# A change to a kernel

A Trainium2 kernel in raw Bass. Each change is traced through the code before it is run; then its result is given, and at the end why.

## The inputs

From the reference program:

~~~python
D_MODEL = 1024
BATCH = 1
SEQ = 1024
DEPTH = 1
DEC_BATCH = 8
DEC_SEQ = 1
PAST_LEN = 8192
PAGE_SIZE = 128
N_META = 16
LN_EPS = 1e-5
GLA_HEADS = 4
GLA_DK = (D_MODEL // 2) // GLA_HEADS
GLA_DV = D_MODEL // GLA_HEADS
GLA_RANK = 16
GLA_TAU = 16.0
GLA_CHUNK = 64
HEAD_DIM = 64
ATT_HEADS = D_MODEL // HEAD_DIM
ATT_KV_HEADS = 4
GQA_GROUP = ATT_HEADS // ATT_KV_HEADS
WINDOW = 128
ATT_BLOCK = 128
REL_BUCKETS = 32
REL_MAX_DIST = 128
N_GROUPS = 4
EXPERTS_PER_GROUP = 8
N_EXPERTS = N_GROUPS * EXPERTS_PER_GROUP
TOP_K = 2
D_EXPERT = D_MODEL // 2
MOE_BLOCK = 128
ALPHA = (2.0 * DEPTH) ** 0.25
BETA = (8.0 * DEPTH) ** -0.25
PROJ_SIZES = (GLA_HEADS * GLA_DK, GLA_HEADS * GLA_DK, GLA_HEADS * GLA_DV, GLA_HEADS * GLA_DV, GLA_RANK,
              ATT_HEADS * HEAD_DIM, ATT_KV_HEADS * HEAD_DIM, ATT_KV_HEADS * HEAD_DIM, D_MODEL, D_MODEL)
PROJ_WIDTH = sum(PROJ_SIZES)
kernel_name = "hybrid_gla_swa_sink_hmoe_step"
~~~

The reference program's inputs, by name, type and shape:

~~~text
x_prompt: float32 [1, 1024, 1024]
x_sample: float32 [8, 1, 1024]
state_gla: float32 [1, 8, 4, 128, 256]
cache_swa_k: float32 [1, 8, 128, 4, 64]
cache_swa_v: float32 [1, 8, 128, 4, 64]
meta_tokens: float32 [16, 1024]
ln_emb_g: float32 [1024]
ln_emb_b: float32 [1024]
rel_bias: float32 [32, 16]
w_in: float32 [1, 1024, 6672]
gk_up: float32 [1, 16, 512]
gk_bias: float32 [1, 512]
gla_norm_g: float32 [1, 256]
sinks: float32 [1, 16]
w_out: float32 [1, 1024, 1024]
ln1_g: float32 [1, 1024]
ln1_b: float32 [1, 1024]
w_router_group: float32 [1, 1024, 4]
b_router_group: float32 [1, 4]
w_router_expert: float32 [1, 1024, 32]
b_router_expert: float32 [1, 32]
w_gate: float32 [1, 32, 1024, 512]
w_up: float32 [1, 32, 1024, 512]
w_down: float32 [1, 32, 512, 1024]
ln2_g: float32 [1, 1024]
ln2_b: float32 [1, 1024]
~~~

## The kernel

This version passes the check below. Parts that the changes do not touch are left out, as marked.

~~~python
from contextlib import ExitStack
import concourse.bass as bass
from concourse import mybir
F32 = mybir.dt.float32
F32R = mybir.dt.float32r
I32 = mybir.dt.int32
U32 = mybir.dt.uint32
ACT = mybir.ActivationFunctionType
ALU = mybir.AluOpType
X = mybir.AxisListType.X
ds = bass.ds
P = 128
D = 1024
KC = D // P
META = 16
NB = 9
NS = 8
PAD0 = P - META
G = 4
DK, DV, RANK, HD, HPG = 128, 256, 16, 64, 4
# ... lines 21 to 33 left out
WIDE = 4
# ... lines 35 to 38 left out
def upto(n):
    return n + 1 + CREDIT
def build(nc, A, R):
# ... lines 42 to 52 left out
    mg_dram = nc.dram_tensor("mg_dram", (NB, P, D), F32).ap()
    h1_dram = nc.dram_tensor("h1_dram", (NB * P, D), F32).ap()
    brow_dram = nc.dram_tensor("brow_dram", (HEADS, P * LROW), F32).ap()
    stash_dram = nc.dram_tensor("stash_dram", (NS, G, 3, DV), F32).ap()
# ... lines 57 to 60 left out
    both = ctx
    PS = ctx.enter_context(nc.psum_tensor("PS", [P, 8, 512], F32))
    ident = sb(both, "ident", [P, P])
# ... lines 64 to 71 left out
    asq = sb(both, "asq", [P, G, 2, NS])
# ... lines 73 to 166 left out
    wo_hi = sb(sC, "wo_hi", [P, KC, D], F32R)
    wo_lo = sb(sC, "wo_lo", [P, KC, D], F32R)
# ... lines 169 to 172 left out
    mg = [sb(sC, f"mg{s}", [P, D]) for s in range(2)]
# ... lines 174 to 177 left out
    aqo = sb(sS, "aqo", [HD, G, 2, NS])
# ... lines 179 to 183 left out
    gath = sb(sS, "gath", [NS, G, 3, DV])
# ... lines 185 to 190 left out
    oT = sb(sS, "oT", [HD, HPG, G, NS])
    oS, oQ = (k[:].rearrange("t (g c) k -> t g (c k)", g=G) for k in km)
# ... lines 193 to 195 left out
    mT_hi = [sb(sC, f"mT_hi{s}", [P, D], F32R) for s in range(2)]
    mT_lo = [sb(sC, f"mT_lo{s}", [P, D], F32R) for s in range(2)]
# ... lines 198 to 234 left out
    raw = sb(sE, "raw", [P, 6, 2048])
    st = raw[:, 0:4].rearrange("p g (n e) -> p g n e", n=NS)
# ... lines 237 to 254 left out
    c_rin = sem("c_rin")
# ... lines 256 to 268 left out
    t_T = ssem("t_T")
    t_hi = ssem("t_hi")
    t_lo = ssem("t_lo")
# ... lines 272 to 283 left out
    w_raw = [sem(f"w_raw{j}") for j in range(6)]
    b_hi = ssem("b_hi")
    b_lo = ssem("b_lo")
# ... lines 287 to 289 left out
    b_gg = ssem("b_gg")
# ... lines 291 to 297 left out
    b_va = ssem("b_va")
# ... lines 299 to 308 left out
    b_vrc = ssem("b_vrc")
    b_eg = ssem("b_eg")
    b_bs = ssem("b_bs")
# ... lines 312 to 318 left out
    b_pc = ssem("b_pc")
    b_pd = ssem("b_pd")
# ... lines 321 to 333 left out
    b_oa = ssem("b_oa")
# ... lines 335 to 338 left out
    b_stg = sem("b_stg")
    b_fin = ssem("b_fin")
    b_kT = ssem("b_kT")
    b_ko = ssem("b_ko")
    b_gout = sem("b_gout")
    act_s, dve_s, pool_s = sem("act_s"), sem("dve_s"), sem("pool_s")
# ... lines 345 to 352 stand in the diff
    s_shift = sem("s_shift")
    s_new = sem("s_new")
    s_win = sem("s_win")
    s_out = sem("s_out")
    o_small = sem("o_small")
    h_in = [sem(f"h_in{s}") for s in range(2)]
# ... lines 359 to 381 left out
    BF = lambda t: t.bitcast(F32)
# ... lines 383 to 392 left out
    def use(b, s):
        return b // 2 if isinstance(b, int) else (b - s) // 2
# ... lines 395 to 432 left out
        last = u - 5 if u < 8 else u - 3
# ... lines 434 to 448 left out
    def stash_done(eng, g):
        eng.wait_ge(b_std, 48 * (g + 1))
        eng.wait_ge(b_stg, g + 1)
    def stageB_done(eng):
        eng.wait_ge(b_gout, 48 * G)
        stash_done(eng, G - 1)
        eng.wait_ge(b_mg, upto(G * NB - 1))
        for s in range(2):
            eng.wait_ge(b_mo[s], 16 * (1 + G * NB // 2))
# ... lines 458 to 464 left out
    def _(sp):
# ... lines 466 to 470 left out
        def x_load(b):
            sp.wait_ge(n_xn, upto(b - 2))
            sp.dma_start(x_t[b % 2][:], A["x_prompt"][0, (b - 1) * P:b * P, :]).then_inc(e_x[b % 2], 16)
# ... lines 474 to 477 left out
        sp.dma_start(x_t[0][0:NS, :], A["x_sample"].rearrange("n o d -> (n o) d")).then_inc(e_x[0], 16)
        sp.dma_start(x_t[0][PAD0:P, :], A["meta_tokens"]).then_inc(e_x[0], 16)
        sp.dma_start(x_t[1][:], A["x_prompt"][0, 0:P, :]).then_inc(e_x[1], 16)
        sp.dma_start(lne_g[:], A["ln_emb_g"].rearrange("(o n) -> o n", o=1).to_broadcast([P, D])).then_inc(c_in, 16)
        sp.dma_start(lne_b[:], A["ln_emb_b"].rearrange("(o n) -> o n", o=1).to_broadcast([P, D])).then_inc(c_in, 16)
# ... lines 483 to 486 left out
        sp.dma_start(gkup[:], A["gk_up"][0]).then_inc(b_gk, 16)
        sp.dma_start(gkb[:], A["gk_bias"][0].rearrange("(g p) -> p g", p=P), allow_slow_non_contiguous=True).then_inc(b_gk, 16)
        sp.dma_start(relb[:], A["rel_bias"]).then_inc(c_rin, 16)
        sp.dma_start(onehot[:], A["onehot"]).then_inc(c_rin, 16)
# ... lines 491 to 510 left out
        def wide_load(g, j):
            c = (IN_V, IN_R, IN_GA, IN_GB)[j] + g * DV
            p = WIDE * g + j
            if p >= 2:
                sp.wait_ge(b_lo, upto(p - 2))
            sp.dma_start(braw[:, j % 2], w_in[:, :, c:c + DV]).then_inc(w_raw[j], 16)
        for r in (6, 7, 8):
            raw_load(r)
        for b in range(NB):
            sp.wait_ge(t_hi, upto(b))
            sp.wait_ge(e_lo, upto(b))
            for i, t in enumerate((xa_hi, xa_lo)):
                sp.dma_start(hl_dram[b, i].rearrange("p (k n) -> p k n", k=KC),
                             BF(t[:, b // 3, :, (b % 3) * P:(b % 3 + 1) * P])).then_inc(e_hl, 16)
# ... lines 525 to 533 left out
        sp.dma_start(R["swa_k_sample"][0, :, 0:WIN - 1], A["cache_swa_k"][0, :, 1:WIN]).then_inc(s_shift, 16)
        raw_load(15)
        raw_load(16)
        sp.dma_start(R["swa_v_sample"][0, :, 0:WIN - 1], A["cache_swa_v"][0, :, 1:WIN]).then_inc(s_shift, 16)
# ... lines 538 to 544 left out
        def nd_load(g, b, s, n):
            if not (isinstance(n, int) and n < 2):
                for done in (b_sc, b_qq, b_ax, b_mn, b_vt):
                    wait_apart(sp, done, upto(n - 2))
            if b == 2:
                sp.wait_ge(b_stg, g + 1)
            sp.dma_start(nd[s][:].rearrange("p c n -> p (c n)"), nd_dram[g, b]).then_inc(b_nd[s], 16)
        def ka_load(g, b, s, n):
            if n:
                sp.wait_ge(b_sc, upto(n - 1))
            if g:
# ... lines 556 to 561 stand in the diff
        nd_load(0, 0, 0, 0)
        nd_load(0, 1, 1, 1)
        ka_load(0, 0, 0, 0)
        sp.dma_start(sink[:], A["sinks"][0:1, :].to_broadcast([P, HEADS])).then_inc(b_gn, 16)
        sp.dma_start(gn[:], A["gla_norm_g"][0:1, :].to_broadcast([P, DV])).then_inc(b_gn, 16)
        bias_loads(0)
        for g in range(G):
            n0 = g * NB
            for b in range(1, NB):
                s = (g + b) % 2
                if b > 1:
                    nd_load(g, b, s, n0 + b)
                ka_load(g, b, s, n0 + b)
                if g + 1 < G and b in (1, 7):
# ... lines 576 to 581 stand in the diff
                sp.wait_ge(b_bv, upto(2 * g + 1))
# ... lines 583 to 611 stand in the diff
        sp.wait_ge(s_new, 32)
        sp.wait_ge(s_shift, 32)
        for n in range(NS):
            sp.dma_start(Kw[:, n], R["swa_k_sample"][0, n]).then_inc(s_win, 16)
        sp.dma_start(Vw[:], R["swa_v_sample"][0].rearrange("n j g d -> j n g d")).then_inc(s_win, 16)
        for h in range(HPG):
            sp.dma_start(sbias[32 * h:32 * h + 32, :],
                         bass.AP(tensor=brow_dram.tensor, offset=brow_dram.offset + h * P * LROW + WIN,
                                 ap=[[HPG * P * LROW, G], [0, NS], [1, WIN]])).then_inc(b_gn, 16)
# ... lines 621 to 628 stand in the diff
        sp.dma_start(wr[:, :, 4:], A["w_router_expert"][0].rearrange("(k p) n -> p k n", p=P)).then_inc(o_small, 16)
        sp.dma_start(br[:, 0:4], A["b_router_group"][0:1, :].to_broadcast([P, 4])).then_inc(o_small, 16)
        sp.dma_start(br[:, 4:], A["b_router_expert"][0:1, :].to_broadcast([P, NE])).then_inc(o_small, 16)
        for a in range(2):
            sp.dma_start(obuf_dram[(NE + a * NB) * P:(NE + (a + 1) * NB) * P, :],
# ... lines 634 to 645 stand in the diff
            if not (isinstance(b, int) and b < 2):
# ... lines 647 to 652 stand in the diff
        def o_step(b, s):
            mg_load(b + 2, s)
            h1_store(b - 1, 1 - s)
            h_load(b + 1, 1 - s)
        def m_load(t, e, j):
            src = A[("w_gate", "w_up", "w_down")[j // 2]][0]
            kc, half = (KC, j % 2) if j < 4 else (DE // P, j % 2)
# ... lines 660 to 667 stand in the diff
            o_step(2 * i + 2, 0)
        h1_store(6, 0)
        h_load(8, 0)
        sp.wait_ge(s_out, 16 * (G + 2))
# ... lines 672 to 709 left out
        def f_store(b, s):
            sp.wait_ge(n_h, upto(2 * NB + b))
            if b == 0:
                sp.dma_start(R["y_sample"].rearrange("n o d -> (n o) d"), ya[0:NS, 0]).then_inc(h_out[0], 16)
            else:
                sp.dma_start(R["y_prompt"][0, ds((b - 1) * P, P), :], ya[:, b]).then_inc(h_out[s], 16)
        sp.dma_start(ln2_g[:], A["ln2_g"][0:1, :].to_broadcast([P, D])).then_inc(f_small, 16)
        sp.dma_start(ln2_b[:], A["ln2_b"][0:1, :].to_broadcast([P, D])).then_inc(f_small, 16)
# ... lines 718 to 723 left out
        sp.wait_ge(s_out, 16 * (G + 2))
        sp.wait_ge(b_gout, 16 * 3 * G)
    @block.gpsimd
    def _(pool):
# ... lines 728 to 751 left out
        def hT_load(b, s, n):
            if not (isinstance(n, int) and n < 2):
                wait_apart(pool, b_gg, upto(n - 2))
            for i in range(2):
                pool.dma_start(hT_hl[s][:, i], hl_dram[ds(b, 1), i].rearrange("o p n -> p (o n)")).then_inc(b_hp[s], 16)
        for g in range(G):
            n0 = g * NB
            def step(n, b, s, uses, first):
                if not (isinstance(n, int) and n == G * NB - 1):
                    hT_load((b + 1) % NB if isinstance(b, int) else b + 1, 1 - s, n + 1)
                if first:
                    pool.wait_ge(b_bi, 16 * HPG * (g + 1))
                    pool.wait_ge(b_bs, upto(n0 - 1))
                    pool.tensor_copy(bias[:, 1], bias[:, 0]).then_inc(b_bv, 1)
                    pool.wait_ge(b_bv, upto(2 * g))
                    pool.memset(bias[:, 1, :, 0:PAD0], NEG).then_inc(b_bv, 1)
                    pool.wait_ge(b_gn, 32)
                if first:
                    pool.wait_ge(b_va, upto(n))
                    pool.wait_ge(b_nd[s], 16 * (uses + 1))
                    pool.wait_ge(b_kd, 32 * (n + 1))
                    pool.tensor_copy(asq[:, g], nd[s][:, 2:4, 0:NS])
                    pool.tensor_copy(ska[:, g], ka[s][0:HD, 0:NS])
                    pool.tensor_copy(sva[:, g], va[s][0:NS, :]).then_inc(b_stg, 1)
                wait_apart(pool, b_rr, upto(n))
                if first:
                    pool.wait_ge(b_rg, upto(n - 1))
                pool.tensor_tensor(rr[:], rr[:], gn[:], ALU.mult).then_inc(b_rg, 1)
                if first:
                    pool.wait_ge(b_rg, upto(n))
                    pool.wait_ge(b_vrc, upto(n))
                    for j, t in enumerate((vr[0:NS, 0:DV], rr[0:NS, :], Rt[0:NS, 1, :])):
                        pool.dma_start(stash_dram[:, g, j], t).then_inc(b_std, 16)
                wait_apart(pool, b_oa, upto(n))
                pool.tensor_tensor(oa[:], oa[:], Rt[:, 1], ALU.mult).then_inc(b_ob, 1)
                wait_apart(pool, b_ob, upto(n))
                wait_apart(pool, b_mo[s], 16 * (1 + uses))
                pool.tensor_tensor(mgo[s][:], yg[:], oa[:], ALU.add).then_inc(b_mg, 1)
                wait_apart(pool, b_mg, upto(n))
                pool.dma_start(mg_dram[ds(b, 1), :, g * DV:(g + 1) * DV].rearrange("o p n -> p (o n)"),
                               mgo[s][:]).then_inc(b_mo[s], 16)
            s0_, s1_ = g % 2, 1 - g % 2
            step(n0, 0, s0_, n0 // 2, True)
            with pool.Fori(0, 3) as i:
                step(n0 + 1 + 2 * i, 2 * i + 1, s1_, (n0 + 1) // 2 + i, False)
                step(n0 + 2 + 2 * i, 2 * i + 2, s0_, (n0 + 2) // 2 + i, False)
            step(n0 + 7, 7, s1_, (n0 + 7) // 2, False)
            step(n0 + 8, 8, s0_, (n0 + 8) // 2, False)
            pool.wait_ge(b_fin, upto(g))
            pool.dma_start(R["gla_state_prompt"][0, 0, g], Sf[:]).then_inc(b_gout, 16)
# ... lines 802 to 808 stand in the diff
        pool.iota(etab[:, 0:NE], [[1, NE]], base=0, channel_multiplier=0).then_inc(pool_s, 1)
        pool.memset(qm[:], 0.0).then_inc(s_qm, 1)
        pool.wait_ge(o_small, 96)
# ... lines 812 to 819 left out
        def gather(t, s, free):
            if free:
                pool.wait_ge(t_T, upto(2 * NB + t - 2))
# ... lines 823 to 834 left out
        last = 2 * iters + 1
# ... lines 836 to 850 left out
    def _(act):
# ... lines 852 to 857 left out
        def first(b, s):
# ... lines 859 to 862 left out
            act.wait_ge(t_T, upto(b - 2))
            if b >= 2:
                act.wait_ge(h_out[s], stored(0, s, use(b, s)))
            act.activation(hn[s][:], x_t[s][:], ACT.Identity, bias=st0[s][:, 14:15], scale=st0[s][:, 15:16]).then_inc(n_xn, 1)
        def high(r):
# ... lines 868 to 870 left out
            act.copy(chunk(r)[0][:], nraw[r % 3][:]).then_inc(n_whi, 1)
        def e_hT(b):
            act.wait_ge(t_T, upto(b))
            act.copy(xa_hi[:, b // 3, :, (b % 3) * P:(b % 3 + 1) * P],
                     PS[:, 6 * (b % 2):6 * (b % 2) + 2].rearrange("p a (c n) -> p (a c) n", n=P)).then_inc(t_hi, 1)
        def evacuate(*unit):
# ... lines 877 to 879 left out
            if kind == "lr":
                act.copy(lrT[:, tc * T3:(tc + 1) * T3], PS[0:RANK, 3 + m % 3, 0:T3]).then_inc(n_ev, 1)
# ... lines 882 to 887 left out
            else:
                act.copy(ev[k % 3][:], PS[:, 3 + m % 3, 0:T3]).then_inc(n_ev, 1)
# ... lines 890 to 892 left out
        def wide(g, j):
            act.wait_ge(w_raw[j], 16 * (g + 1))
            h = 2 * g + j // 2
            if h >= 3:
                act.wait_ge(b_gg if h % 2 == 0 else b_vr, upto((h - 3) // 2 * NB + 8))
            act.copy(w_hi[half_slot(g, j)][:, :, j % 2 * DV:(j % 2 + 1) * DV], braw[:, j % 2]).then_inc(b_hi, 1)
# ... lines 899 to 947 left out
        for u in range(5, 20):
# ... lines 949 to 952 left out
            if u in (7, 9, 11, 13):
                wide(0, (u - 7) // 2)
# ... lines 955 to 964 left out
        def gate_out(n, first):
# ... lines 966 to 970 left out
                act.activation(gse[:, n // NB], g16[:, 0:NS], ACT.Exp, scale=1.0 / TAU)
# ... lines 972 to 977 stand in the diff
            n0 = g * NB
            def step(n, s, uses, first, pieces=()):
                if first and g:
                    wide(g, 3)
# ... lines 982 to 989 stand in the diff
                if not first:
                    stash_done(act, g)
                    if g:
                        act.wait_ge(b_gout, 48 * g)
                act.copy(vr[:], PS[:, 2]).then_inc(b_vrc, 1)
                wait_apart(act, b_vrc, upto(n))
                wait_apart(act, b_E2, upto(n - 1))
# ... lines 997 to 1003 stand in the diff
                lo = P if first else 0
                for h in range(HPG):
                    act.activation(Sc[:, h, lo:], Sc[:, h, lo:], ACT.Exp, bias=nmx[:, h:h + 1], accum_out=su[:, h:h + 1])
                act.activation(es[:], sk[:], ACT.Exp).then_inc(b_P, 1)
                if not (isinstance(n, int) and n == G * NB - 1):
                    gate_out(n + 1, isinstance(n, int) and (n + 1) % NB == 0)
                wait_apart(act, b_gg, upto(n))
                wait_apart(act, b_R, upto(n - 1))
                act.activation(Et[:, 1:3].rearrange("p a n -> p (a n)"), PS[:, 3], ACT.Exp, scale=-1.0).then_inc(b_eg, 1)
                wait_apart(act, b_pt, upto(n))
                if first:
                    act.sem_inc(b_pc, 1)
                else:
                    act.copy(Pt[:, 0].rearrange("p h q -> p (h q)"), PS[:, 0]).then_inc(b_pc, 1)
                wait_apart(act, b_o, upto(n))
                wait_apart(act, b_E2, upto(n))
                act.activation(Et[:, 0], PS[:, 7, 0:DV], ACT.Square, accum_out=ssq[:]).then_inc(b_sq, 1)
                wait_apart(act, b_sq, upto(n))
# ... lines 1022 to 1040 stand in the diff
        act.wait_ge(s_dve, S_NMX)
        act.activation(sS2[:], sS2[:], ACT.Exp, bias=sm8[:, 1:2], accum_out=sm8[:, 3:4]).then_inc(act_s, 1)
        act.activation(sm8[:, 4:5], sm8[:, 2:3], ACT.Exp).then_inc(act_s, 1)
        act.wait_ge(s_dve, S_SSQ)
# ... lines 1045 to 1051 stand in the diff
            act.copy(mT_hi[s][:], PS[:, 0:2].rearrange("p a n -> p (a n)")).then_inc(t_hi, 1)
        def o_copy(b):
            act.wait_ge(u_T, upto(b))
            act.wait_ge(o_rl, upto(b - 1))
            act.copy(h1T[:], PS[:, 4:6].rearrange("p a n -> p (a n)")).then_inc(u_c, 1)
# ... lines 1057 to 1086 left out
        def high(t, j):
            act.wait_ge(w_raw[j], 16 * (RAW_BASE[j] + t + 1))
            act.wait_ge(*piece_used(t - 1, j))
            act.wait_ge(*piece_lo(t - 1, j))
            act.copy(wm_hi[:, j], raw[:, j]).then_inc(m_hi[j // 4], 1)
# ... lines 1092 to 1097 left out
        act.wait_ge(s_out, 16 * (G + 2))
        iters = 15 + (act.value_load(novr[0:1, 0:1], min_val=0, max_val=16) + 1) // 2
        def x_high(t):
            act.wait_ge(t_T, upto(2 * NB + t))
            act.wait_ge(*piece_used(t - 1, 3))
            act.copy(xT_hi[:], PS[:, 0:2].rearrange("p a n -> p (a n)")).then_inc(t_hi, 1)
        def m_step(t, s, uses, prev, more):
# ... lines 1105 to 1118 left out
            act.copy(hT_hi[:], PS[:, 4]).then_inc(u_c, 1)
            if prev:
                y_out(t - 1, 1 - s, uses)
        def y_out(t, s, uses):
            act.wait_ge(*piece_used(t, 5))
            act.wait_ge(m_yo[s], 16 * (1 + uses))
            act.copy(yb[s][:], PS[:, 5:7].rearrange("p a n -> p (a n)")).then_inc(m_ya, 1)
# ... lines 1126 to 1137 left out
        def f_diag(b):
            act.activation(dg[:, b, 0], ident[:], ACT.Copy, scale=wts[:, b, 0:1])
            act.activation(dg[:, b, 1], ident[:], ACT.Copy, scale=wts[:, b, 1:2]).then_inc(f_dg, 1)
# ... lines 1141 to 1150 left out
    def _(dve):
        count = [0]
        def link(ins):
            count[0] += 1
            ins.then_inc(dve_s, 1)
            dve.wait_ge(dve_s, count[0])
        dve.memset(nraw[0][:], 0.0)
        dve.memset(x_t[0][:], 0.0).then_inc(c_rel, 1)
        def e_stats(b, s):
            if isinstance(b, int) and b == 0:
                dve.wait_ge(e_x[0], 32)
            else:
                dve.wait_ge(e_x[s], 16 * (2 - s + use(b, s)))
# ... lines 1164 to 1171 left out
        def low(r):
            dve.wait_ge(n_whi, r + 1)
            hi, lo = chunk(r)
            dve.tensor_tensor(lo[:], nraw[r % 3][:], BF(hi[:]), ALU.subtract).then_inc(n_wlo, 1)
        def e_low(b):
            dve.wait_ge(t_hi, upto(b))
            c = slice((b % 3) * P, (b % 3 + 1) * P)
            dve.tensor_tensor(xa_lo[:, b // 3, :, c], PS[:, 6 * (b % 2):6 * (b % 2) + 2].rearrange("p a (c n) -> p (a c) n", n=P),
                              BF(xa_hi[:, b // 3, :, c]), ALU.subtract).then_inc(e_lo, 1)
        def wide(g, j):
            dve.wait_ge(b_hi, upto(g * WIDE + j))
            c = slice(j % 2 * DV, (j % 2 + 1) * DV)
            t = half_slot(g, j)
            dve.tensor_tensor(w_lo[t][:, :, c], braw[:, j % 2], BF(w_hi[t][:, :, c]), ALU.subtract).then_inc(b_lo, 1)
# ... lines 1186 to 1220 left out
        dve.wait_ge(c_rin, 32)
# ... lines 1222 to 1243 left out
        def gate(n, s, uses):
# ... lines 1245 to 1249 left out
            dve.tensor_tensor(g16[:], mn[:], ax[:], ALU.subtract).then_inc(b_g16, 1)
# ... lines 1251 to 1255 left out
        def prepare(n, s, first):
# ... lines 1257 to 1268 left out
            else:
                wait_apart(dve, b_T, upto(n - 1))
# ... lines 1271 to 1276 stand in the diff
            n0 = g * NB
            def step(n, s, uses, first, variant, pieces=()):
# ... lines 1279 to 1281 left out
                if first and g:
                    wide(g, 3)
# ... lines 1284 to 1289 left out
                for half in range(2):
# ... lines 1291 to 1295 left out
                    last = dve.scalar_tensor_tensor(dst, PS[:, half].rearrange("p (c k) -> p c k", c=2)[:, :, lo:],
                                                    HD ** -0.5, bs, ALU.mult, ALU.add)
                last.then_inc(b_bs, 1)
                wait_apart(dve, b_bs, upto(n))
# ... lines 1300 to 1307 left out
                dve.tensor_tensor(sk[:], sink[:, g * HPG:(g + 1) * HPG], mx[:], ALU.subtract)
                dve.tensor_scalar(nmx[:], mx[:], -1.0, None, ALU.mult).then_inc(b_nmx, 1)
                wait_apart(dve, b_A, upto(n))
                dve.tensor_tensor(At[:], PS[:, 6, 0:P], causal[:], ALU.mult)
                dve.tensor_copy(kd[:], PS[:, 6, P:2 * P]).then_inc(b_At, 1)
# ... lines 1313 to 1319 stand in the diff
                dve.tensor_tensor(Tn[:], PS[:, 6, DV:2 * DV], Sm[:], ALU.add).then_inc(b_T, 1)
                wait_apart(dve, b_eg, upto(n))
# ... lines 1322 to 1326 left out
                if not first:
                    stash_done(dve, g)
# ... lines 1329 to 1347 left out
                dve.tensor_tensor(oa[:].rearrange("p (h d) -> p h d", h=HPG),
                                  PS[:, 7, DV:2 * DV].rearrange("p (h d) -> p h d", h=HPG),
# ... lines 1350 to 1369 stand in the diff
        link(dve.tensor_copy(kt8[:].rearrange("n g k -> n (g k)"), PS[0:NS, 0]))
        mark(dve.tensor_copy(knew[:].rearrange("n g d -> n (g d)"), PS[0:NS, 1, 0:G * HD]), s_dve)
# ... lines 1372 to 1374 left out
        mark(last, s_qm)
        dve.wait_ge(c_rin, 64)
        for half, src in enumerate((asq[0:HD], aqo[:])):
            for c in range(2):
                last = dve.tensor_copy(aq4[:, :, :, 2 * c + half], src[:, :, c, :])
        mark(last, s_dve)
        def key_masks(g):
            if g >= 2:
                dve.wait_ge(s_pe, S_OUTER + 2 * (g - 2) + 1)
            mark(dve.tensor_tensor(km[g % 2][:], kt8[:, g:g + 1, :].to_broadcast([NS, NS, P]),
                                   ident[0:NS, 0:NS].rearrange("t (n o) -> t n o", o=1).to_broadcast([NS, NS, P]),
                                   ALU.mult), s_dve)
# ... lines 1387 to 1389 left out
        for g in range(G):
            for half in range(2):
                dve.wait_ge(s_pe, S_OUTER + 2 * g + half)
                for n in range(4 * half, 4 * half + 4):
                    last = dve.scalar_tensor_tensor(st[:, g, n], st[:, g, n], gse[:, g, n:n + 1],
                                                    PS[:, 2 + n // 2, (n % 2) * DV:(n % 2 + 1) * DV], ALU.mult, ALU.add)
# ... lines 1396 to 1409 stand in the diff
        dve.wait_ge(s_pe, S_TR)
        link(dve.scalar_tensor_tensor(sS2[:], PS[:, 4, 0:P], HD ** -0.5, sbias[:], ALU.mult, ALU.add))
        link(dve.reduce_max(sm8[:, 0:1], sS2[:], X))
        link(dve.tensor_tensor(sm8[:, 0:1], sm8[:, 0:1], ssink[:], ALU.max))
        link(dve.tensor_tensor(sm8[:, 2:3], ssink[:], sm8[:, 0:1], ALU.subtract))
        mark(dve.tensor_scalar(sm8[:, 1:2], sm8[:, 0:1], -1.0, None, ALU.mult), s_dve)
# ... lines 1416 to 1418 left out
        mark(dve.tensor_scalar(sS2[:], sS2[:], sm8[:, 6:7], None, ALU.mult), s_dve)
        dve.wait_ge(s_pe, S_PT)
        mark(dve.tensor_copy(sPT[:], PS[:, 4, 0:P]), s_dve)
        dve.wait_ge(s_pe, S_PV)
        for h in range(HPG):
# ... lines 1424 to 1440 stand in the diff
            dve.scalar_tensor_tensor(hh[s][:], hh[s][:], ALPHA, PS[:, 2:4].rearrange("p a n -> p (a n)"),
                                     ALU.mult, ALU.add).then_inc(o_zz, 1)
# ... lines 1443 to 1451 left out
            dve.tensor_tensor(lg[:, ds((b + 1) % NB if isinstance(b, int) else b + 1, 1)].rearrange("p o n -> p (o n)"), PS[:, 6, 0:4 + NE], br[:], ALU.add).then_inc(o_lg, 1)
        def o_step(b, s):
# ... lines 1454 to 1460 stand in the diff
        with dve.Fori(0, 3) as i:
# ... lines 1462 to 1479 left out
        def choose(part, exps):
# ... lines 1481 to 1483 left out
            mark(dve.tensor_tensor(gq[0][:, part], gl, bc(rt["gm"][:, part], 4), ALU.subtract), d_g)
# ... lines 1485 to 1521 left out
        def low(t, j):
            dve.wait_ge(*piece_hi(t, j))
            dve.tensor_tensor(wm_lo[:, j], raw[:, j], BF(wm_hi[:, j]), ALU.subtract).then_inc(m_lo[j // 4], 1)
# ... lines 1525 to 1574 left out
        def x_low(t):
            dve.wait_ge(t_hi, upto(2 * NB + t))
            dve.tensor_tensor(xT_lo[:], PS[:, 0:2].rearrange("p a n -> p (a n)"), BF(xT_hi[:]), ALU.subtract).then_inc(t_lo, 1)
        def m_step(t, s, uses, prev, more):
# ... lines 1579 to 1593 left out
            dve.tensor_tensor(hT_lo[:], PS[:, 4], BF(hT_hi[:]), ALU.subtract).then_inc(m_hlo, 1)
# ... lines 1595 to 1632 left out
    def _(pe):
# ... lines 1634 to 1637 left out
        def transposes(bank, src, count):
            for k in range(count):
                last = pe.transpose(PS[:, bank + k // 4, (k % 4) * P:(k % 4 + 1) * P], src[:, k * P:(k + 1) * P], ident[:])
            return last
# ... lines 1642 to 1647 left out
        def e_transposes(b):
            pe.wait_ge(n_h, upto(b))
            pe.wait_ge(e_lo, upto(b - 2))
            transposes(6 * (b % 2), hn[b % 2], KC).then_inc(t_T, 1)
# ... lines 1652 to 1689 left out
        for g in range(G):
            n0 = g * NB
            def step(n, s, uses, loads, first):
# ... lines 1693 to 1698 left out
                def wide(out, j, cols=slice(0, 512)):
                    t = half_slot(g, j)
                    for k in range(KC):
                        last = split_product(out[:, cols], x_hi(k), x_lo(k), w_hi[t][:, k, cols], w_lo[t][:, k, cols], k == 0, k == KC - 1)
                    return last
                if not (isinstance(n, int) and n == 0):
                    wait_apart(pe, b_hp[s], 32 * loads)
                if first:
                    pe.wait_ge(b_lo, upto(g * WIDE + 1))
                wait_apart(pe, b_vrc, upto(n - 1))
                wide(PS[:, 2], 0).then_inc(b_vr, 1)
                wait_apart(pe, b_nd[s], 16 * (uses + 1))
                wait_apart(pe, b_kd, 32 * (n + 1))
                wait_apart(pe, b_pc, upto(n - 1))
                wait_apart(pe, b_pd, upto(n - 1))
# ... lines 1714 to 1720 left out
                wait_apart(pe, b_va, upto(n - 1))
                if isinstance(n, int) and n == 0:
                    pe.wait_ge(n_ev, len(units))
                pe.transpose(PS[:, 5, 0:HD], nd[s][HD:P, 4, :], ident[HD:P, HD:P]).then_inc(b_vt, 1)
                wait_apart(pe, b_qq, upto(n))
                wait_apart(pe, b_T, upto(n - 1))
                if first and g:
                    pe.wait_ge(b_ko, upto(g - 1))
                pe.matmul(PS[:, 6, 0:P], kk[:], qq[:], start=True, stop=True)
                pe.transpose(PS[:, 6, P:2 * P], kk[:], ident[:]).then_inc(b_A, 1)
                wait_apart(pe, b_eg, upto(n - 1))
                if first:
                    pe.wait_ge(b_lo, upto(g * WIDE + 2))
                    wide(PS[:, 3], 2, slice(0, DV))
                    pe.wait_ge(b_lo, upto(g * WIDE + 3))
                    wide(PS[:, 3], 2, slice(DV, 2 * DV)).then_inc(b_gg, 1)
                else:
                    wide(PS[:, 3], 2).then_inc(b_gg, 1)
                wait_apart(pe, b_P, upto(n))
                wait_apart(pe, b_bs, upto(n))
                for h in range(HPG):
                    if not first:
                        pe.transpose(PS[:, 0, h * P:(h + 1) * P], Sc[:, h, 0:P], ident[:])
                    last = pe.transpose(PS[:, 1, h * P:(h + 1) * P], Sc[:, h, P:2 * P], ident[:])
                last.then_inc(b_pt, 1)
                wait_apart(pe, b_oa, upto(n - 1))
                wait_apart(pe, b_At, upto(n))
                wait_apart(pe, b_vrc, upto(n))
# ... lines 1749 to 1752 left out
                wait_apart(pe, b_va, upto(n))
                wait_apart(pe, b_pc, upto(n))
                wait_apart(pe, b_pd, upto(n))
                for h in range(HPG):
                    o = PS[:, 7, DV + h * HD:DV + (h + 1) * HD]
# ... lines 1758 to 1761 left out
            s0_, s1_ = g % 2, 1 - g % 2
            step(n0, s0_, n0 // 2, (n0 + 1) // 2, True)
            with pe.Fori(0, 3) as i:
                step(n0 + 1 + 2 * i, s1_, (n0 + 1) // 2 + i, (n0 + 2) // 2 + i, False)
                step(n0 + 2 + 2 * i, s0_, (n0 + 2) // 2 + i, (n0 + 3) // 2 + i, False)
            step(n0 + 7, s1_, (n0 + 7) // 2, (n0 + 8) // 2, False)
# ... lines 1768 to 1775 stand in the diff
            last = pe.transpose(PS[0:NS, 1, g * HD:(g + 1) * HD], ska[0:HD, g, :], ident[0:HD, 0:HD])
        last.then_inc(s_pe, 1)
        def outer(g):
            pe.wait_ge(s_dve, S_KM[g])
            for half in range(2):
                if g:
                    pe.wait_ge(s_dve, S_STATE[g - 1] + half)
                for n in range(4 * half, 4 * half + 4):
                    last = pe.matmul(PS[:, 2 + n // 2, (n % 2) * DV:(n % 2 + 1) * DV], km[g % 2][:, n, :], gath[:, g, 0, :],
                                     start=True, stop=True)
                last.then_inc(s_pe, 1)
        def read_out(g):
            pe.wait_ge(s_dve, S_STATE[g] + 1)
            for n in range(NS):
                last = pe.matmul(PS[0:NS, g // 2, (g % 2) * DV:(g % 2 + 1) * DV], qm[:, g, n, :], st[:, g, n],
# ... lines 1791 to 1793 left out
        pe.wait_ge(c_rin, 64)
        outer(0)
        for g in range(1, G):
            outer(g)
# ... lines 1798 to 1803 stand in the diff
            for m in range(4):
                g, n = (4 * a + m) // NS, (4 * a + m) % NS
                last = pe.transpose(PS[0:HD, 6 + a % 2, m * P:(m + 1) * P], Kw[:, n, g], ident[:])
            last.then_inc(s_pe, 1)
        pe.wait_ge(act_s, 8)
        for g in range(G):
            for n in range(NS):
# ... lines 1811 to 1816 stand in the diff
        pe.transpose(PS[:, 4, 0:P], sS2[:], ident[:]).then_inc(s_pe, 1)
        pe.wait_ge(s_dve, S_PTC)
        for g in range(G):
            for n in range(NS):
                m = g * NS + n
                last = pe.matmul(PS[0:HD, 5, 4 * m:4 * m + 4], Vw[:, n, g, :],
                                 sPT[:].rearrange("k (q m) -> k q m", q=4)[:, :, m], start=True, stop=True)
        last.then_inc(s_pe, 1)
        pe.wait_ge(s_dve, S_OTC)
# ... lines 1826 to 1840 stand in the diff
            for half in range(2):
                c = slice(half * 512, half * 512 + 512)
                for k in range(KC):
                    last = split_product(PS[:, 2 + half], mT_hi[s][:, k * P:(k + 1) * P], mT_lo[s][:, k * P:(k + 1) * P],
                                         wo_hi[:, k, c], wo_lo[:, k, c], k == 0, k == KC - 1)
            last.then_inc(o_z, 1)
        def o_h1T(b, s):
            pe.wait_ge(n_h, upto(NB + b))
            pe.wait_ge(u_c, upto(b - 1))
            transposes(4, hh[s], KC).then_inc(u_T, 1)
# ... lines 1851 to 1856 stand in the diff
        def o_step(b, s):
            o_product(b, s)
# ... lines 1859 to 1866 stand in the diff
            o_step(2 * i + 1, 1)
            o_step(2 * i + 2, 0)
# ... lines 1869 to 1913 left out
        def x_transposes(t, s, uses):
            pe.wait_ge(m_x[s], 16 * (uses + 1))
            pe.wait_ge(t_lo, upto(NB + t - 1))
            strided_transposes(0, xw[s], KC).then_inc(t_T, 1)
        def m_step(t, s, uses, prev, more):
            pe.wait_ge(t_lo, upto(NB + t))
# ... lines 1920 to 1951 left out
RESULTS = (("y_prompt", (1, 1024, D)), ("y_sample", (NS, 1, D)), ("gla_state_prompt", (1, 1, G, DK, DV)),
# ... lines 1953 to 1962 left out
def kernel(**inputs):
# ... lines 1964 to 1969 left out
    A = {n: nc.dram_tensor(f"in_{n}", a.shape, F32, kind="ExternalInput").ap() for n, a in arrays.items()}
    R = {n: nc.dram_tensor(f"out_{n}", shape, F32, kind="ExternalOutput").ap() for n, shape in RESULTS}
# ... lines 1972 to 1974 left out
~~~

## The check

Each version is built for the chip and then run in the instruction-level simulator with its race detector on. The run must end, and the outputs must be finite and agree with the reference within bounds. A version can fail by a data race, a semaphore race, a deadlock, NaN or inf, wrong values, a read of memory that it has not written, or a refusal by the build. The simulator fills memory that was never written with NaN and refuses most reads of bytes that still belong to an earlier tile.

## Change 1, to the kernel above

~~~diff
--- before.py
+++ after.py
@@ -345,8 +345,8 @@
     s_pe = sem("s_pe")
     S_KT8, S_OUTER, S_OG, S_KT, S_SC, S_TR, S_PT, S_PV, S_OT = 1, 2, 10, 11, 19, 20, 21, 22, 23
     s_dve = sem("s_dve")
-    S_KNEW, S_AQ, S_KM, S_STATE, S_SSQ, S_ST, S_NMX, S_PROB, S_PTC, S_OTC, S_MERGED = (
-        1, 2, (3, 4, 7, 10), (5, 8, 11, 13), 16, 17, 18, 19, 20, 21, 22)
+    S_KNEW, S_AQ, S_KM, S_STATE, S_SSQ, S_ST, S_NMX, S_PROB, S_PTC, S_OTC, S_OTREAD, S_MERGED = (
+        1, 2, (3, 4, 7, 10), (5, 8, 11, 13), 16, 17, 18, 19, 20, 21, 22, 23)
     s_qm = sem("s_qm")
     d_g, d_O, d_pre, d_route = (sem(n) for n in ("d_g", "d_O", "d_pre", "d_route"))
     s_in = sem("s_in")
@@ -556,6 +556,12 @@
                 sp.wait_ge(b_kT, upto(g - 1))
             for half in range(2):
                 sp.dma_start(ka[s][half * HD:(half + 1) * HD, :], nd_dram[g, b, 0:HD, 4 * P:5 * P]).then_inc(b_kd, 16)
+        wout = A["w_out"][0].rearrange("(k p) n -> p k n", p=P)
+        def wout_load(c):
+            if c >= 2:
+                sp.wait_ge(b_lo, upto(G * WIDE + 3 - c))
+            sp.dma_start(raw[:, 4 + c % 2].rearrange("p (k n) -> p k n", k=2),
+                         wout[:, 2 * c:2 * c + 2, :]).then_inc(w_raw[4 + c % 2], 16)
         sp.wait_ge(n_acc, len(units))
         for k in range(3):
             sp.wait_ge(n_sto[k], 16 * (len(stores) // 3))
@@ -576,6 +582,8 @@
                     wide_load(g + 1, 0 if b == 1 else 2)
                 if g + 1 < G and b in (2, 8):
                     wide_load(g + 1, 1 if b == 2 else 3)
+                if g + 1 == G and b in (2, 3):
+                    wout_load(b - 2)
             if g + 1 < G:
                 nd_load(g + 1, 0, (g + 1) % 2, n0 + 9)
                 sp.wait_ge(b_bs, upto(n0 + 8))
@@ -583,29 +591,24 @@
                 bias_loads(g + 1)
                 nd_load(g + 1, 1, g % 2, n0 + 10)
                 ka_load(g + 1, 0, (g + 1) % 2, n0 + 9)
+        wout_load(3)
         sp.wait_ge(b_gg, upto(G * NB - 1))
+        stash_done(sp, G - 1)
+        sp.dma_start(gath[:].rearrange("n g c e -> n (g c e)"),
+                     stash_dram.rearrange("n g c e -> n (g c e)")).then_inc(c_rin, 16)
+        sp.dma_start(aqo[:].rearrange("d g c n -> d (g c n)"), asq[HD:P].rearrange("d g c n -> d (g c n)")).then_inc(c_rin, 16)
         def state_load(g):
             sp.dma_start(st[:, g], A["state_gla"][0, :, g].rearrange("n k e -> k n e")).then_inc(s_in, 16)
         state_load(0)
         state_load(1)
-        wout = A["w_out"][0].rearrange("(k p) n -> p k n", p=P)
-        def wout_load(c):
-            if c >= 2:
-                sp.wait_ge(b_lo, upto(G * WIDE - 1 + c - 1))
-            sp.dma_start(raw[:, 4 + c % 2].rearrange("p (k n) -> p k n", k=2),
-                         wout[:, 2 * c:2 * c + 2, :]).then_inc(w_raw[4 + c % 2], 16)
+        wout_load(2)
         stageB_done(sp)
         def mg_load(k, s):
             if not (isinstance(k, int) and k < 2):
                 sp.wait_ge(t_T, upto(NB + k - 2))
             sp.dma_start(mg[s][:], mg_dram[ds((k + 1) % NB, 1)].rearrange("o p n -> p (o n)")).then_inc(h_in[s], 16)
-        sp.dma_start(gath[:].rearrange("n g c e -> n (g c e)"),
-                     stash_dram.rearrange("n g c e -> n (g c e)")).then_inc(c_rin, 16)
-        sp.dma_start(aqo[:].rearrange("d g c n -> d (g c n)"), asq[HD:P].rearrange("d g c n -> d (g c n)")).then_inc(c_rin, 16)
         state_load(2)
         state_load(3)
-        wout_load(0)
-        wout_load(1)
         sp.wait_ge(s_dve, S_KNEW)
         sp.dma_start(R["swa_k_sample"][0, :, WIN - 1], knew[:]).then_inc(s_new, 16)
         sp.dma_start(R["swa_v_sample"][0, :, WIN - 1], sva[:]).then_inc(s_new, 16)
@@ -621,8 +624,6 @@
             sp.dma_start(ssink[32 * h:32 * h + 32, :],
                          bass.AP(tensor=A["sinks"].tensor, offset=A["sinks"].offset + h,
                                  ap=[[HPG, G], [0, NS], [1, 1]])).then_inc(b_gn, 16)
-        wout_load(2)
-        wout_load(3)
         sp.dma_start(ln1_g[:], A["ln1_g"][0:1, :].to_broadcast([P, D])).then_inc(o_small, 16)
         sp.dma_start(ln1_b[:], A["ln1_b"][0:1, :].to_broadcast([P, D])).then_inc(o_small, 16)
         sp.dma_start(wr[:, :, 0:4], A["w_router_group"][0].rearrange("(k p) n -> p k n", p=P)).then_inc(o_small, 16)
@@ -634,12 +635,6 @@
                          h_dram.rearrange("b p n -> (b p) n")).then_inc(s_out, 16)
         for k in range(2):
             mg_load(k, k)
-        sp.wait_ge(s_dve, S_STATE[G - 1] + 1)
-        for g in range(G):
-            sp.dma_start(R["gla_state_sample"][0, :, g].rearrange("n k e -> k n e"), st[:, g]).then_inc(s_out, 16)
-        sp.wait_ge(s_dve, S_MERGED)
-        sp.dma_start(mg_dram[0, 0:NS, :], oS.rearrange("n g e -> n (g e)")).then_inc(s_new, 16)
-        sp.wait_ge(s_new, 48)
         def blk(k):
             return (k + 1) % NB if isinstance(k, int) else k + 1
         def h_load(b, s):
@@ -647,6 +642,15 @@
                 sp.wait_ge(u_T, upto(b - 2))
                 sp.wait_ge(h_out[s], stored(1, s, use(b, s)))
             sp.dma_start(hh[s][:], h_dram[ds(blk(b), 1)].rearrange("o p n -> p (o n)")).then_inc(e_x[s], 16)
+        sp.wait_ge(s_pe, S_SC)
+        h_load(0, 0)
+        h_load(1, 1)
+        sp.wait_ge(s_dve, S_STATE[G - 1] + 1)
+        for g in range(G):
+            sp.dma_start(R["gla_state_sample"][0, :, g].rearrange("n k e -> k n e"), st[:, g]).then_inc(s_out, 16)
+        sp.wait_ge(s_dve, S_MERGED)
+        sp.dma_start(mg_dram[0, 0:NS, :], oS.rearrange("n g e -> n (g e)")).then_inc(s_new, 16)
+        sp.wait_ge(s_new, 48)
         def h1_store(b, s):
             sp.wait_ge(n_h, upto(NB + b))
             sp.dma_start(h1_dram[ds(blk(b) * P, P), :], hh[s][:]).then_inc(h_out[s], 16)
@@ -660,8 +664,6 @@
             v = src[ds(e, 1)].rearrange("o (p k) n -> p (o k) n", p=P)
             v = v[:, half * kc // 2:(half + 1) * kc // 2, :]
             sp.dma_start(raw[:, j].rearrange("p (k n) -> p k n", k=kc // 2), v).then_inc(w_raw[j], 16)
-        h_load(0, 0)
-        h_load(1, 1)
         mg_load(2, 0)
         with sp.Fori(0, 3) as i:
             o_step(2 * i + 1, 1)
@@ -802,7 +804,7 @@
             pool.wait_ge(b_ko, upto(g))
             pool.dma_start(R["swa_k_prompt"][0, 0, :, g, :], kout[:]).then_inc(b_gout, 16)
             pool.dma_start(R["swa_v_prompt"][0, 0, :, g, :], va[s0_][:]).then_inc(b_gout, 16)
-        stageB_done(pool)
+        pool.wait_ge(b_gg, upto(G * NB - 1))
         pool.iota(ioti[:, 0:P], [[1, P]], base=0, channel_multiplier=0).then_inc(pool_s, 1)
         pool.iota(ioti[:, P:P + 1], [[0, 1]], base=0, channel_multiplier=1).then_inc(pool_s, 1)
         pool.iota(toki[:], [[P, NB]], base=0, channel_multiplier=1).then_inc(pool_s, 1)
@@ -972,6 +974,10 @@
             act.activation(ek[:], b16[:], ACT.Exp, bias=bm[:, 0:1], scale=-1.0 / TAU)
             act.activation(ebm[:], bm[:, 0:1], ACT.Exp)
             act.activation(eq[:], b16[:], ACT.Exp, bias=bm[:, 1:2], scale=1.0 / TAU).then_inc(b_eq, 1)
+        def out_high(c):
+            act.wait_ge(w_raw[4 + c % 2], 16 * (c // 2 + 1))
+            act.wait_ge(b_gg, upto((G - 1) * NB - 1))
+            act.copy(wo_hi[:, 2 * c:2 * c + 2].rearrange("p k n -> p (k n)"), raw[:, 4 + c % 2]).then_inc(b_hi, 1)
         gate_in(0, 0, 0)
         gate_out(0, True)
         for g in range(G):
@@ -982,8 +988,10 @@
                 if not (isinstance(n, int) and n == G * NB - 1):
                     gate_in(n + 1, 1 - s, uses)
                 for j in pieces:
-                    if j < 2:
+                    if j < 2 and g + 1 < G:
                         wide(g + 1, j)
+                    elif j < 2:
+                        out_high(j)
                 wait_apart(act, b_vr, upto(n))
                 wait_apart(act, b_rr, upto(n - 1))
                 wait_apart(act, b_o, upto(n - 1))
@@ -997,7 +1005,7 @@
                 act.activation(Et[:, 0], vr[:, DV:2 * DV], ACT.Exp, scale=-1.0)
                 wait_apart(act, b_vt, upto(n))
                 act.copy(va[s][:], PS[:, 5, 0:HD]).then_inc(b_va, 1)
-                if 2 in pieces:
+                if 2 in pieces and g + 1 < G:
                     wide(g + 1, 2)
                 wait_apart(act, b_nmx, upto(n))
                 wait_apart(act, b_den, upto(n - 1))
@@ -1022,19 +1030,17 @@
                 wait_apart(act, b_yg, upto(n - 1))
                 rsqrt(ssq[:], lnv[:], rstd[:], b_lv, b_rs, upto(n), scale=1.0 / DV)
             s0_, s1_ = g % 2, 1 - g % 2
-            more = g + 1 < G
             step(n0, s0_, (n0 + 1) // 2, True)
             with act.Fori(0, 2) as i:
                 step(n0 + 1 + 2 * i, s1_, (n0 + 2) // 2 + i, False)
                 step(n0 + 2 + 2 * i, s0_, (n0 + 3) // 2 + i, False)
-            step(n0 + 5, s1_, (n0 + 6) // 2, False, (0,) if more else ())
-            step(n0 + 6, s0_, (n0 + 7) // 2, False, (1,) if more else ())
+            step(n0 + 5, s1_, (n0 + 6) // 2, False, (0,))
+            step(n0 + 6, s0_, (n0 + 7) // 2, False, (1,))
             step(n0 + 7, s1_, (n0 + 8) // 2, False)
-            step(n0 + 8, s0_, (n0 + 9) // 2, False, (2,) if more else ())
+            step(n0 + 8, s0_, (n0 + 9) // 2, False, (2,))
         stageB_done(act)
-        for c in range(4):
-            act.wait_ge(w_raw[4 + c % 2], 16 * (c // 2 + 1))
-            act.copy(wo_hi[:, 2 * c:2 * c + 2].rearrange("p k n -> p (k n)"), raw[:, 4 + c % 2]).then_inc(b_hi, 1)
+        out_high(2)
+        out_high(3)
         for a in range(8):
             act.wait_ge(s_pe, S_KT + a)
             act.copy(KT[:].rearrange("p g n k -> p (g n k)")[:, a * 512:(a + 1) * 512], PS[0:HD, 6 + a % 2]).then_inc(act_s, 1)
@@ -1045,7 +1051,7 @@
         act.activation(s8[:, 1], s8[:, 0], ACT.Ln, bias=eps_c[0:NS, :], scale=1.0 / DV).then_inc(act_s, 1)
         act.wait_ge(act_s, 11)
         act.activation(s8[:, 2], s8[:, 1], ACT.Exp, scale=-0.5).then_inc(act_s, 1)
-        act.wait_ge(s_dve, S_MERGED)
+        act.wait_ge(s_pe, S_PV)
         def o_high(b, s):
             act.wait_ge(t_T, upto(NB + b))
             act.wait_ge(o_z, upto(b - 2))
@@ -1271,6 +1277,10 @@
                 dve.tensor_scalar(Sm[:], Tn[:], e2[:, 0:1], ebm[:, 0:1], ALU.mult, ALU.mult).then_inc(b_Sm, 1)
             wait_apart(dve, b_Sm, upto(n))
             dve.tensor_copy(e2[:], eq[:, P - 1:P]).then_inc(b_e2, 1)
+        def out_low(c):
+            dve.wait_ge(b_hi, upto(G * WIDE + c))
+            dve.tensor_tensor(wo_lo[:, 2 * c:2 * c + 2].rearrange("p k n -> p (k n)"), raw[:, 4 + c % 2],
+                              BF(wo_hi[:, 2 * c:2 * c + 2].rearrange("p k n -> p (k n)")), ALU.subtract).then_inc(b_lo, 1)
         gate(0, 0, 0)
         prepare(0, 0, True)
         for g in range(G):
@@ -1313,7 +1323,10 @@
                 if not last_step:
                     gate(n + 1, 1 - s, uses)
                 for j in pieces:
-                    wide(g + 1, j)
+                    if g + 1 < G:
+                        wide(g + 1, j)
+                    elif j:
+                        out_low(2 - j)
                 wait_apart(dve, b_pt, upto(n))
                 dve.tensor_copy(Pt[:, 1].rearrange("p h q -> p (h q)"), PS[:, 1]).then_inc(b_pd, 1)
                 wait_apart(dve, b_up, upto(n))
@@ -1350,20 +1363,20 @@
                                   rden[:].rearrange("p (h o) -> p h o", o=1).to_broadcast([P, HPG, HD]),
                                   ALU.mult).then_inc(b_oa, 1)
             s0_, s1_ = g % 2, 1 - g % 2
-            more = g + 1 < G
             step(n0, s0_, (n0 + 1) // 2, True, 0)
             with dve.Fori(0, 2) as i:
                 step(n0 + 1 + 2 * i, s1_, (n0 + 2) // 2 + i, False, (2 - i) // 2)
                 step(n0 + 2 + 2 * i, s0_, (n0 + 3) // 2 + i, False, 0)
-            step(n0 + 5, s1_, (n0 + 6) // 2, False, 0, (0,) if more else ())
-            step(n0 + 6, s0_, (n0 + 7) // 2, False, 0, (1,) if more else ())
+            step(n0 + 5, s1_, (n0 + 6) // 2, False, 0, (0,))
+            step(n0 + 6, s0_, (n0 + 7) // 2, False, 0, (1,))
             step(n0 + 7, s1_, (n0 + 8) // 2, False, 0)
-            step(n0 + 8, s0_, (n0 + 9) // 2, False, 0, (2,) if more else ())
+            step(n0 + 8, s0_, (n0 + 9) // 2, False, 0, (2,))
             if g:
                 dve.wait_ge(b_gout, 48 * g)
             dve.wait_ge(b_kT, upto(g))
             dve.tensor_copy(kout[:], PS[:, 6, 0:HD]).then_inc(b_ko, 1)
-        stageB_done(dve)
+        dve.wait_ge(b_gg, upto(G * NB - 1))
+        stash_done(dve, G - 1)
         def mark(ins, s):
             ins.then_inc(s, 1)
         dve.wait_ge(s_pe, S_KT8)
@@ -1396,14 +1409,14 @@
                 mark(last, s_dve)
             if g + 2 < G:
                 key_masks(g + 2)
-            dve.wait_ge(b_hi, upto(G * WIDE + g))
-            dve.tensor_tensor(wo_lo[:, 2 * g:2 * g + 2].rearrange("p k n -> p (k n)"), raw[:, 4 + g % 2],
-                              BF(wo_hi[:, 2 * g:2 * g + 2].rearrange("p k n -> p (k n)")), ALU.subtract).then_inc(b_lo, 1)
         dve.wait_ge(s_pe, S_OG)
         link(dve.tensor_copy(oS.rearrange("n (a g) e -> n a (g e)", a=2), PS[0:NS, 0:2]))
         mark(dve.tensor_tensor(oQ, oS, oS, ALU.mult), s_dve)
         dve.wait_ge(s_dve, S_SSQ - 1)
         mark(dve.reduce_sum(s8[:, 0], oQ, X), s_dve)
+        stageB_done(dve)
+        out_low(3)
+        out_low(2)
         dve.wait_ge(s_pe, S_SC)
         mark(dve.tensor_copy(sT[:], PS[:, 2, 0:P]), s_dve)
         dve.wait_ge(b_gn, 32 + 16 * 8)
@@ -1424,17 +1437,18 @@
             last = dve.tensor_copy(oT[:, h].rearrange("d g n -> d (g n)"),
                                    PS[0:HD, 5, 0:P].rearrange("d (m q) -> d m q", q=HPG)[:, :, h])
         mark(last, s_dve)
+        def o_low(b, s):
+            dve.wait_ge(t_hi, upto(NB + b))
+            dve.tensor_tensor(mT_lo[s][:], PS[:, 0:2].rearrange("p a n -> p (a n)"), BF(mT_hi[s][:]), ALU.subtract).then_inc(t_lo, 1)
+        o_low(0, 0)
         dve.wait_ge(act_s, 12)
         link(dve.tensor_tensor(oS, oS, s8[:, 2].rearrange("n (g o) -> n g o", o=1).to_broadcast([NS, G, DV]), ALU.mult))
         link(dve.tensor_tensor(oS, oS, gath[:, :, 1], ALU.mult))
         dve.wait_ge(s_pe, S_OT)
-        link(dve.tensor_tensor(oQ, PS[0:NS, 0:2].rearrange("n a (g e) -> n (a g) e", e=DV), gath[:, :, 2], ALU.mult))
+        mark(dve.tensor_tensor(oQ, PS[0:NS, 6:8].rearrange("n a (g e) -> n (a g) e", e=DV), gath[:, :, 2], ALU.mult), s_dve)
+        dve.wait_ge(s_dve, S_OTREAD)
         mark(dve.tensor_tensor(oS, oS, oQ, ALU.add), s_dve)
-        dve.wait_ge(s_dve, S_MERGED)
         dve.wait_ge(o_small, 96)
-        def o_low(b, s):
-            dve.wait_ge(t_hi, upto(NB + b))
-            dve.tensor_tensor(mT_lo[s][:], PS[:, 0:2].rearrange("p a n -> p (a n)"), BF(mT_hi[s][:]), ALU.subtract).then_inc(t_lo, 1)
         def o_norm(b, s):
             dve.wait_ge(o_z, upto(b))
             dve.wait_ge(e_x[s], 16 * (6 - 2 * s + use(b, s) + 1))
@@ -1454,7 +1468,6 @@
             o_norm(b, s)
             o_low(b + 2, s)
             o_logits(b - 1)
-        o_low(0, 0)
         o_low(1, 1)
         o_norm(0, 0)
         o_low(2, 0)
@@ -1768,8 +1781,9 @@
             step(n0 + 8, s0_, (n0 + 8) // 2, (n0 + 9) // 2, False)
             pe.wait_ge(b_T, upto(n0 + 8))
             pe.transpose(PS[:, 6, 0:HD], ka[s0_][0:HD, :], ident[0:HD, 0:HD]).then_inc(b_kT, 1)
-        stageB_done(pe)
-        pe.wait_ge(b_ko, upto(G - 1))
+        pe.wait_ge(b_stg, G)
+        for done in (b_bs, b_pc, b_pd, b_vrc, b_va, b_eg):
+            pe.wait_ge(done, upto(G * NB - 1))
         for g in range(G):
             pe.transpose(PS[0:NS, 0, g * P:(g + 1) * P], gsk[:, g, :], ident[:])
         for g in range(G):
@@ -1798,6 +1812,8 @@
             read_out(g - 1)
         read_out(G - 1).then_inc(s_pe, 1)
         pe.wait_ge(s_win, 16 * 9)
+        pe.wait_ge(b_ko, upto(G - 1))
+        pe.wait_ge(b_oa, upto(G * NB - 1))
         for a in range(8):
             if a >= 2:
                 pe.wait_ge(act_s, a - 1)
@@ -1811,6 +1827,12 @@
                 m = g * NS + n
                 last = pe.matmul(PS[:, 2, m:m + 97:32], KT[:, g, n, :], aq4[:, g, n, :], start=True, stop=True)
         last.then_inc(s_pe, 1)
+        def o_transposes(b, s):
+            pe.wait_ge(h_in[s], 16 * (use(b, s) + 1))
+            pe.wait_ge(t_lo, upto(b - 1))
+            transposes(0, mg[s], KC).then_inc(t_T, 1)
+        pe.wait_ge(s_dve, S_SSQ - 1)
+        o_transposes(0, 0)
         pe.wait_ge(s_dve, S_ST)
         pe.transpose(PS[:, 4, 0:P], sT[:], ident[:]).then_inc(s_pe, 1)
         pe.wait_ge(s_dve, S_PROB)
@@ -1826,15 +1848,8 @@
         for g in range(G):
             for h in range(HPG):
                 c = (g % 2) * DV + h * HD
-                last = pe.transpose(PS[0:NS, g // 2, c:c + HD], oT[:, h, g, :], ident[0:HD, 0:HD])
+                last = pe.transpose(PS[0:NS, 6 + g // 2, c:c + HD], oT[:, h, g, :], ident[0:HD, 0:HD])
         last.then_inc(s_pe, 1)
-        pe.wait_ge(b_lo, upto(G * WIDE - 1 + 4))
-        pe.wait_ge(s_dve, S_MERGED)
-        pe.wait_ge(o_small, 96)
-        def o_transposes(b, s):
-            pe.wait_ge(h_in[s], 16 * (use(b, s) + 1))
-            pe.wait_ge(t_lo, upto(b - 1))
-            transposes(0, mg[s], KC).then_inc(t_T, 1)
         def o_product(b, s):
             pe.wait_ge(t_lo, upto(b))
             pe.wait_ge(o_zz, upto(b - 1))
@@ -1851,6 +1866,8 @@
         def o_logits(b):
             pe.wait_ge(u_c, upto(b))
             pe.wait_ge(o_lg, upto(b - 1))
+            pe.wait_ge(s_dve, S_OTREAD)
+            pe.wait_ge(o_small, 96)
             for k in range(KC):
                 last = pe.matmul(PS[:, 6, 0:4 + NE], h1T[:, k * P:(k + 1) * P], wr[:, k, :], start=(k == 0), stop=(k == KC - 1))
             last.then_inc(o_rl, 1)
@@ -1859,8 +1876,8 @@
             o_h1T(b - 1, 1 - s)
             o_transposes(b + 2, s)
             o_logits(b - 1)
-        o_transposes(0, 0)
         o_transposes(1, 1)
+        pe.wait_ge(b_lo, upto(G * WIDE - 1 + 4))
         o_product(0, 0)
         o_transposes(2, 0)
         with pe.Fori(0, 3) as i:
~~~

### Trace

1. Inventory, in diff order.
 - `s_dve` names: S_OTREAD=22 is new, S_MERGED moves to 23.
 - SP: `wout_load` moves up, with a new `b_lo` threshold. Chunks 0 and 1 go at g=3, b=2 and 3; chunk 3 follows the loop and chunk 2 follows two state loads. It touches raw[4], raw[5] and w_raw[4..5].
 - SP: the gath/aqo loads (c_rin) precede `stageB_done`; `h_load(0,0)` and `h_load(1,1)` follow S_SC.
 - Pool: `stageB_done` becomes a `b_gg` wait.
 - ACT: `out_high(0)` and `out_high(1)` enter steps 32 and 33; the S_MERGED wait becomes S_PV.
 - DVE: `out_low(1)` enters step 33 and `out_low(0)` step 35; `out_low(3)` and `out_low(2)` follow SSQ. `o_low(0,0)` precedes the merge, and oQ reads banks 6:8.
 - PE: narrower waits after stage B, an early `o_transposes(0,0)` in banks 0 and 1, S_OT output in banks 6 and 7, and `b_lo`/`o_small` waits moved.

2. `b_lo` numbering. Stage B's wide pieces take indices 0..15. For g=3 DVE runs `elif j: out_low(2 - j)`: (0,) gives nothing, (1,) gives chunk 1 at index 16, and (2,) gives chunk 0 at index 17. Then come chunk 3 at 18 and chunk 2 at 19. SP waits `upto(G * WIDE + 3 - c)`: chunk 3 waits on 16 and refills raw[5] after chunk 1's low; chunk 2 waits on 17 and refills raw[4] after chunk 0's. PE's final `upto(G * WIDE - 1 + 4)` is 19. All four match.

3. `b_hi` numbering. ACT's order is 0, 1, 2, 3, giving 16..19; DVE waits `upto(G * WIDE + c)`. Chunk 3's low needs 19, which also covers chunk 2. `w_raw[4 + c % 2]` is awaited at 16 and then 32, and the second load cannot start before the first chunk's low, so each wait has one meaning.

4. Do chunks 0 and 1 load over a live buffer? braw's allocation is left out. It has the size of raw[4:6] (2·8·256·4 = 16 KiB), so overlap is possible. The last wide lows are 14 and 15. `wout_load(0)` follows `ka_load(3,2,s,29)`, which waits `b_sc` upto(28). PE reaches step 28 only after step 27's `pe.wait_ge(b_lo, upto(g * WIDE + 3))`, which is 15. That orders both braw halves even with no direct wait in `wout_load`.

5. Does writing wo_hi chunks 0 and 1 during g=3 hit live weights? `wide` recycles three half slots: h=6 takes h=3's, h=7 takes h=4's, so h=5's is idle after `b_gg` step 26. `out_high` waits `b_gg, upto((G - 1) * NB - 1)`, which is 26. One half slot of hi weights is 16 KiB, as are two wo_hi chunks. DVE's lows follow through `b_hi`. The exact placement is left out.

6. Deadlock in the group loop? `out_high(0)` at step 32 needs the SP load at b=2, whose gate is step 28. SP issues the b=8 loads before `wout_load(3)` blocks on DVE step 33. `wout_load(2)` blocks on step 35, which needs nothing later from SP. ACT finishes `out_high(2)` and `out_high(3)` before the KT copies, and both loads precede SP's `stageB_done`. No cycle appears.

7. gath and aqo. `stash_done(sp, G - 1)` waits for all 12 stash stores and four `b_stg`, so stash_dram and asq are written. Consumers still wait `c_rin` 64. DVE's earlier wait at 32 lies far before these increments.

8. PE after stage B. Banks 0 and 1 are read by score DVE (`b_bs`) and Pt copies (`b_pc`, `b_pd`); bank 2 by `b_vrc`; bank 3 by `b_eg`; bank 5 by `b_va`. `outer(0)` also waits S_KM[0], reached only after DVE leaves stage B. Banks 6 and 7 are next written by the KT transposes, after the added `b_ko` and `b_oa` waits. `s_win` further implies SP passed `stageB_done`. The gsk writer is left out.

9. `s_dve` count: knew 1, aq 2, masks 3 and 4, states 5,6, mask 7, states 8,9, mask 10, states 11,12 and 13,14, oQ 15, ssq 16. PE's `S_SSQ - 1` = 15 follows the linked copy of banks 0:2, so `o_transposes(0,0)` overwrites nothing still needed. Then ST 17, NMX 18, PROB 19, PTC 20, OTC 21, OTREAD 22, MERGED 23. The removed wo_lo instructions used `b_lo`, leaving this count alone.

10. Early transposes and their readers. `mg_load(0)` precedes SP's S_SC wait, so PE's `h_in[0]` can be met. ACT copies after S_PV and `t_T`; DVE subtracts after `t_hi`; `o_transposes(1,1)` waits `t_lo` upto(0). The S_OT transposes move to banks 6 and 7, where ACT's KT reads ended at `act_s` 8, already awaited. Columns end at 256+192+64 = 512. DVE reads them as one PSUM input beside SBUF gath, which the Trainium skill's limit of one PSUM tensor input permits. `o_logits` is bank 6's next writer and waits S_OTREAD.

11. The merge. `link` waits order both oS products, and S_OTREAD is awaited before the add, so oQ has landed. S_MERGED then releases the oS store. SP waits s_new 48 before `mg_load(2,0)`, so block 0 (k=8) reads merged rows.

12. Does removing S_MERGED from PE and ACT expose other banks? o_product uses banks 2 and 3: bank 2 was read by ST, bank 3 by the states. `o_h1T` uses 4 and 5, read before PTC and OTC. wo waits `b_lo` 19; wr waits `o_small` in `o_logits`; DVE's br still follows its own `o_small` wait.

13. Early SBUF writes: hh after S_SC, mT_hi[0] after S_PV, qm, gath and kt8 after `b_gg` 35. Which older buffers lie beneath them is left out. S_SC ends reads of Kw and KT, and S_PV ends reads of Vw, so these waits are specific to plausible occupants. For hh and mT no printed line shows a still-live alias.

14. Cycle check at the tail. SP's S_MERGED needs DVE `o_low(0,0)`, which needs ACT, PE's early transpose and an mg load already issued. `o_small` loads and both early h loads also precede it, so the chain ends.

15. Forecast: a pass is likelier. The riskiest visible access is the wout load into raw[4:6] during stage B, closed by `b_sc` upto(28) behind PE's `b_lo` 15 wait. If it fails, the first fault would probably be a data race through an unseen SBUF overlay, for example under gath, qm or mT.

Verdict before the run: it passes the check (chance of passing: 75 in 100).

### Result

The version passed the check. It also gave the right result on a Trainium2 chip.

## Why change 1 passed

A near version failed with a data race:

~~~text
PsumBankConflict: PSUM bank conflict (core 0): PE WRITE(PS) and the earlier DVE READ(PS) both use PSUM bank 0, partitions 0-31, and nothing orders them: the earlier instruction is DVE instruction #1145 and engine PE is only synchronized with DVE instructions through #1144.
Prior Instruction I-8299 : DVE TensorCopy wait:S[s_pe]>=10 out=[dt.float32@km0_set:[[1024, 8], [1, 1024]]] in=[dt.float32@PS_set:[[4096, 8], [1, 1024]]]  update:S[dve_s]++1
[cut]
~~~

From that version to this one:

~~~diff
--- before.py
+++ after.py
@@ -1832,4 +1832,5 @@
             pe.wait_ge(t_lo, upto(b - 1))
             transposes(0, mg[s], KC).then_inc(t_T, 1)
+        pe.wait_ge(s_dve, S_SSQ - 1)
         o_transposes(0, 0)
         pe.wait_ge(s_dve, S_ST)
~~~

The risky move is `o_transposes(0, 0)`. It writes PSUM banks 0 and 1, and it once followed `pe.wait_ge(s_dve, S_MERGED)`. It now comes right after the score matmuls. Banks 0 and 1 still hold the `read_out` sums until DVE runs `link(dve.tensor_copy(oS..., PS[0:NS, 0:2]))`.

Before that point PE's latest wait on `s_dve` is `S_STATE[3] + 1` = 14, which ends before the copy.

The line that holds is `pe.wait_ge(s_dve, S_SSQ - 1)`, a wait for 15. The 15th mark is on the oQ product, which DVE issues only after `link` has waited for the copy to complete. The copy is therefore finished when PE passes.

The near version lacks only this line. Its message names the pair: a PE write to bank 0 and DVE instruction #1145, the TensorCopy that waits on `S[s_pe]>=10` (S_OG), with PE synchronized through #1144 only. The later `S_ST` wait comes after the transposes.

The rule is in the message: two engines on one PSUM bank and partitions need an order. The Trainium skill's PSUM page agrees and says the chip does not arbitrate such accesses. The near version on a chip: not run.

The trace in hindsight. The deciding step is 9: it counts `s_dve` to 15 at oQ and says that this "follows the linked copy of banks 0:2". Recounted, the marks run 1, 2, 3 and 4, 5 to 6, 7, 8 to 9, 10, 11 to 14, 15, 16, as stated. 

Step 15 put the `wout_load` access foremost; the near run shows the bank 0 transposes were the exposed place, which step 9 had closed. Steps 4, 5 and 13 rested partly on left-out lines: the allocations of `braw` and the weight slots, `half_slot`, and the `b_sc` increment. The pass shows no overlay race reported there in the simulator; the reported chip run gave the right result.

To carry over. When a PE write into a PSUM bank is moved ahead of a late wait, find the last engine read of that bank and check that a remaining wait counts past that read's completion, not just past an earlier mark on the same semaphore.
